# A change to a kernel

A Trainium2 kernel in Tile for eight cores. Each change is traced through the code before it is run; then its result is given, and at the end why.

## The inputs

From the reference program:

~~~python
D_MODEL = 2048
BATCH = 1
SEQ = 128
DEPTH = 1
DEC_BATCH = 1
DEC_SEQ = 256
PAST_LEN = 128
GRID_W = 64
HEAD_SIZE = 64
D_A = 2048
N_HEADS_A = D_A // HEAD_SIZE
D_B = 2048
R_DECAY = 96
R_ICLR = 96
N_DIR = 2
RMS_EPS = 1e-6
GN_EPS = HEAD_SIZE * 1e-5
N_SHIFTED = 3 * D_A + N_DIR * (R_DECAY + R_ICLR)
D_IN = N_SHIFTED + D_A + 4 * D_B + 2 * D_MODEL
kernel_name = "hybrid_rwkv7_shortconv_diffusion_step"
_drawn_inputs = setup_float32
def setup_float32(seed: int = 0) -> dict:
    key = jax.random.key(0)
    ks = jax.random.split(key, 26)
    f32 = jnp.float32
    def nrm(k, shape, s):
        return s * jax.random.normal(k, shape, f32)
    def uni(k, shape, lo, hi):
        return jax.random.uniform(k, shape, f32, lo, hi)
    L, H, N = DEPTH, N_HEADS_A, HEAD_SIZE
    return {
        "x_prompt": nrm(ks[0], (BATCH, SEQ, D_MODEL), 1.0),
        "x_sample": nrm(ks[1], (DEC_BATCH, DEC_SEQ, D_MODEL), 1.0),
        "state_wkv_fwd": nrm(ks[2], (DEC_BATCH, L, H, N, N), 0.5),
        "state_wkv_bwd": nrm(ks[3], (DEC_BATCH, L, H, N, N), 0.5),
        "c": nrm(ks[4], (DEC_BATCH, D_MODEL), 1.0),
        "c_ctx": nrm(ks[5], (D_MODEL,), 1.0),
        "ada_w": nrm(ks[6], (L, D_MODEL, 3 * D_MODEL), 0.5 * D_MODEL ** -0.5),
        "ada_b": nrm(ks[7], (L, 3 * D_MODEL), 0.02),
        "norm_g": 1.0 + nrm(ks[8], (L, D_MODEL), 0.02),
        "w_in": nrm(ks[9], (L, D_MODEL, D_IN), D_MODEL ** -0.5),
        "mu_prev": uni(ks[10], (L, N_SHIFTED), 0.0, 0.5),
        "mu_next": uni(ks[11], (L, N_SHIFTED), 0.0, 0.5),
        "w0": uni(ks[12], (L, N_DIR, D_A), -4.0, -0.5),
        "w2": nrm(ks[13], (L, N_DIR, R_DECAY, D_A), 0.3 * R_DECAY ** -0.5),
        "a0": nrm(ks[14], (L, N_DIR, D_A), 0.1),
        "a2": nrm(ks[15], (L, N_DIR, R_ICLR, D_A), R_ICLR ** -0.5),
        "k_k": 0.85 + nrm(ks[16], (L, D_A), 0.05),
        "k_a": 1.0 + nrm(ks[17], (L, D_A), 0.05),
        "r_k": nrm(ks[18], (L, H, N), 0.1),
        "lnx_g": 1.0 + nrm(ks[19], (L, D_A), 0.02),
        "lnx_b": nrm(ks[20], (L, D_A), 0.01),
        "conv_w": nrm(ks[21], (L, 3, D_B), 3 ** -0.5),
        "w_out_a": nrm(ks[22], (L, D_A, D_MODEL), D_A ** -0.5),
        "w_out_b": nrm(ks[23], (L, D_B, D_MODEL), D_B ** -0.5),
        "w_o": nrm(ks[24], (L, D_MODEL, D_MODEL), D_MODEL ** -0.5),
        "final_g": 1.0 + nrm(ks[25], (D_MODEL,), 0.02),
    }
def setup_float32(seed=0):
    import zlib
    import numpy as np
    out = dict(_drawn_inputs(seed))
    spreads = {}
    factors = {'state_wkv_fwd': 6.576,
     'state_wkv_bwd': 6.235,
     'lnx_g': 8.0,
     'lnx_b': 8.0,
     'final_g': 2.718}
    for name, (base, spread) in spreads.items():
        noise = np.random.default_rng([zlib.crc32(name.encode()), seed]).standard_normal(out[name].shape)
        drawn = base * np.exp(spread * noise) if base else spread * noise
        out[name] = __import__('jax').numpy.asarray(drawn.astype(out[name].dtype))
    for name, factor in factors.items():
        out[name] = (out[name] * factor).astype(out[name].dtype)
    return out
def setup_inputs():
    return {k: jnp.asarray(v).astype(jnp.bfloat16) for k, v in setup_float32(0).items()}
~~~

## The kernel

This version passes the check below. Parts that the changes do not touch are left out, as marked.

~~~python
import math
import ml_dtypes
import numpy as np
import concourse.bass as bass
from concourse import mybir
BF = mybir.dt.bfloat16
F32 = mybir.dt.float32
ALU = mybir.AluOpType
ACT = mybir.ActivationFunctionType
GROUPS = [list(range(8))]
AX = ("core_a", "core_b", "hbm")
D = 2048
DA = 2048
R_LORA = 96
N_SHIFT = 3 * DA + 4 * R_LORA
NP_T = 128
T = 384
TP = 388
HP = 392
GN_EPS = 64e-5
RMS_EPS = 1e-6
def input_shard_spec():
# ... lines 23 to 71 left out
    ident = np.eye(128, dtype=np.float32)
# ... lines 73 to 78 left out
        for hp in range(2):
# ... lines 80 to 87 left out
def kernel(tc, ins, outs):
    nc = tc.nc
    V, A, P, TE, SY = nc.vector, nc.scalar, nc.gpsimd, nc.tensor, nc.sync
    from contextlib import ExitStack
    es = ExitStack()
    with es:
        cst = es.enter_context(tc.sbuf_pool(name="cst", bufs=1))
        wp = es.enter_context(tc.sbuf_pool(name="wp", bufs=4))
        sb = es.enter_context(tc.sbuf_pool(name="sb", bufs=1))
        wk = es.enter_context(tc.sbuf_pool(name="wk", bufs=2))
        pz = es.enter_context(tc.psum_pool(name="pz", bufs=3))
        pw = es.enter_context(tc.psum_pool(name="pw", bufs=4))
        pt = es.enter_context(tc.psum_pool(name="pt", bufs=1))
        w_in = ins["w_in"]
        ada_w = ins["ada_w"]
        last_load = []
        def load_w(src_ap, name):
            t = wp.tile([128, 16, 256], BF, name="w", tag="w")
            last_load.append(SY.dma_start(out=t[:], in_=src_ap.rearrange("(k p) c -> p k c", p=128)))
            return t
        def load_in(col0, name):
            return load_w(w_in[0, :, bass.ds(pid * 256 + col0, 256)], name)
        c_np, m_np, s_np = _constants()
        ib = cst.tile([128, 256], BF, name="ib")
        crow = wk.tile([32, 128], BF, name="crow", tag="c", bufs=3)
        x_nat = sb.tile([128, 3, D], BF, name="x_nat", tag="A")
        SY.dma_start(out=crow[0:16, :], in_=ins["c_ctx"][:].rearrange("(a b) -> a b", b=128))
        A.dma_start(out=crow[16:32, :], in_=ins["c"][0, :].rearrange("(a b) -> a b", b=128))
        SY.dma_start(out=x_nat[:, 0, :], in_=ins["x_prompt"][0])
        SY.dma_start(out=x_nat[:, 1:3, :], in_=ins["x_sample"][0].rearrange("(t p) c -> p t c", p=128))
        pid = SY.partition_id()
        A.dma_start(out=ib[:], in_=nc.inline_tensor(c_np, name="cst_ident")[:])
        ident = ib[:, 0:128]
        bones = ib[:, 128:256]
        prow = wk.tile([128, 128], BF, name="prow", tag="c", bufs=3)
        prow2 = wk.tile([128, 128], BF, name="prow2", tag="c", bufs=3)
        P.memset(prow[:], 0.0)
        P.memset(prow2[:], 0.0)
        r0 = 0
        rows = {}
        def add_rows(dst, keys, ap, n):
            nonlocal r0
            SY.dma_start(out=dst[r0 : r0 + n, 0 : ap.shape[-1]], in_=ap)
            step = n // len(keys)
            for i, key in enumerate(keys):
                rows[key] = r0 + i * step
            r0 += n
        def vec(ap):
            return ap.rearrange("(a b) -> a b", b=128)
        add_rows(prow, ["ng"], vec(ins["norm_g"][0, :]), 16)
        for j in range(3):
            add_rows(prow, [f"adab{j}"], vec(ins["ada_b"][0, bass.ds(pid * 256 + j * D, 256)]), 2)
        early = r0
        aw_sh = load_w(ada_w[0, :, bass.ds(pid * 256, 256)], "aw0")
        aw_sc = load_w(ada_w[0, :, bass.ds(pid * 256 + D, 256)], "aw1")
        w_da = wk.tile([128, 16, 48], BF, name="w_da", tag="f", bufs=4)
        SY.dma_start(
            out=w_da[:],
            in_=w_in[0, :, bass.ds(pid * 48 + 3 * DA, 48)].rearrange("(k p) c -> p k c", p=128),
        )
        for g in range(3):
            add_rows(prow, [f"mup{g}"], vec(ins["mu_prev"][0, bass.ds(pid * 256 + g * DA, 256)]), 2)
            add_rows(prow, [f"mun{g}"], vec(ins["mu_next"][0, bass.ds(pid * 256 + g * DA, 256)]), 2)
        add_rows(prow, ["mupd"], ins["mu_prev"][:, bass.ds(pid * 48 + 3 * DA, 48)], 1)
        add_rows(prow, ["mund"], ins["mu_next"][:, bass.ds(pid * 48 + 3 * DA, 48)], 1)
        late = r0
        wz_k = load_in(DA, "wk")
        wz_r = load_in(0, "wr")
        held = last_load[-2:]
        w2t = cst.tile([48, 2, 2, 256], BF, name="w2t")
        a2t = cst.tile([48, 2, 2, 256], BF, name="a2t")
        for d in range(2):
            held.append(SY.dma_start(out=w2t[:, d], in_=ins["w2"][0, d].rearrange("(h p) c -> p h c", p=48)))
            held.append(SY.dma_start(out=a2t[:, d], in_=ins["a2"][0, d].rearrange("(h p) c -> p h c", p=48)))
        for d in range(2):
            add_rows(prow2, [f"w0{d}"], vec(ins["w0"][0, d, :]), 2)
            add_rows(prow2, [f"a0{d}"], vec(ins["a0"][0, d, :]), 2)
        add_rows(prow2, ["kk"], vec(ins["k_k"][0, :]), 2)
        add_rows(prow2, ["ka"], vec(ins["k_a"][0, :]), 2)
# ... lines 167 to 172 left out
        sel12 = cst.tile([12, 6, 128], BF, name="sel12")
        SY.dma_start(out=sel12[:].rearrange("p a f -> p (a f)"), in_=nc.inline_tensor(s_np, name="cst_sel")[:])
        wz_v = load_in(2 * DA, "wv")
        cm = cst.tile([128, 1216], BF, name="cm")
        SY.dma_start(out=cm[:], in_=nc.inline_tensor(m_np, name="cst_masks")[:])
        s0 = cst.tile([64, 2, 4, 64], BF, name="s0")
        SY.dma_start(out=s0[:, 0], in_=ins["state_wkv_fwd"][0, 0].rearrange("h i j -> i h j"))
        SY.dma_start(out=s0[:, 1], in_=ins["state_wkv_bwd"][0, 0].rearrange("h i j -> i h j"))
        scan_m = cst.tile([128, 390], F32, name="scan_m")
# ... lines 182 to 189 left out
        cols = cst.tile([128, 128], F32, name="cols")
        def transpose_cols(src, n, dst):
            ps = pt.tile([128, n], BF, name="ps_cols", tag="t")
            TE.transpose(ps[:], src, ident[0:n, 0:n])
            V.tensor_copy(dst, ps[:])
        ccol = cst.tile([128, 32], F32, name="ccol")
        transpose_cols(crow[:], 32, ccol[:])
        I32 = mybir.dt.int32
        def rsqrt(dst, x, shape, nm):
            y = wk.tile(shape, F32, name=nm + "_y", tag="rq_y")
            a = wk.tile(shape, F32, name=nm + "_a", tag="rq_a")
            V.tensor_scalar(y[:].bitcast(I32), x.bitcast(I32), -0.5, 1597463007.0, op0=ALU.mult, op1=ALU.add)
            for it in range(2):
                V.scalar_tensor_tensor(a[:], y[:], -0.5, y[:], op0=ALU.mult, op1=ALU.mult)
                V.tensor_tensor(a[:], a[:], x, op=ALU.mult)
                res = V.scalar_tensor_tensor(dst if it == 1 else y[:], a[:], 1.5, y[:], op0=ALU.add, op1=ALU.mult)
            return res
        cols1 = cst.tile([128, 64], F32, name="cols1")
        cols2 = cst.tile([128, 128], F32, name="cols2")
        def col(key, b=0):
            i = rows[key] + b
            return (cols1 if i < late else cols2)[:, i : i + 1]
        cth = cst.tile([128, 32], F32, name="cth")
        A.activation(cth[:], ccol[:], ACT.Tanh, scale=0.5)
        V.tensor_scalar(cth[:], cth[:], 0.5, 0.5, op0=ALU.mult, op1=ALU.add)
        csil = cst.tile([128, 2, 16], BF, name="csil")
        V.tensor_tensor(csil[:].rearrange("p a b -> p (a b)"), cth[:], ccol[:], op=ALU.mult)
        transpose_cols(prow[0:early, :], early, cols[:, 0:early])
        ps_mod = pt.tile([128, 8], F32, name="ps_mod", tag="t")
        def mod_mm(ms):
            for m in ms:
                w = aw_sh if m < 2 else aw_sc
                for k in range(16):
                    TE.matmul(ps_mod[:, 2 * m : 2 * m + 2], w[:, k, 128 * (m % 2) : 128 * (m % 2) + 128], csil[:, :, k], start=k == 0, stop=k == 15)
        def allgather(dst, src, pat):
            with tc.collective(replica_groups=GROUPS, shared_outs=[dst], sems=1) as cc:
                (recv,) = cc.sems
                n = cc.remote_dma_broadcast_einops(dst, src, remote_sem=recv, repeat=pat)
                cc.wait_inc(recv, n, acquire=[dst])
                trig = cc.last_trigger
            return getattr(trig, "ins", trig)
        hT = sb.tile([128, 16, HP], BF, name="hT", tag="H")
# ... lines 232 to 234 left out
        sqk = sb.tile([128, D], BF, name="sqk", tag="yaA")
        sqj = sb.tile([128, D], BF, name="sqj", tag="B")
        ssx = [cst.tile([128, 1 + j], F32, name=f"ssx{j}") for j in range(2)]
        rsx = [cst.tile([128, 1 + j], F32, name=f"rsx{j}") for j in range(2)]
        tok0 = (2, 132, 260)
        def x_rsqrt(j):
            V.tensor_scalar(rsx[j][:], ssx[j][:], 1.0 / D, RMS_EPS, op0=ALU.mult, op1=ALU.add)
            return rsqrt(rsx[j][:], rsx[j][:], [128, 1 + j], f"rx{j}")
        def x_scale(t, j):
            return V.tensor_scalar(x_nat[:, t, :], x_nat[:, t, :], rsx[j][:, t - j : t - j + 1], None, op0=ALU.mult)
# ... lines 245 to 249 left out
        tc.add_manual_dep(
# ... lines 251 to 258 left out
        def x_transpose(t, groups=(0, 1)):
            for g in groups:
                ps = pw.tile([128, 8, 128], BF, name="ps_xt", tag="w")
                for k in range(8):
                    kk = g * 8 + k
                    TE.transpose(ps[:, k, :], x_nat[:, t, kk * 128 : kk * 128 + 128], ident)
                dst = hT[:, g * 8 : g * 8 + 8, tok0[t] : tok0[t] + 128]
                if g % 2:
                    A.copy(dst, ps[:])
                else:
                    V.tensor_copy(dst, ps[:])
        order = ExitStack()
        order.enter_context(tc.manual_schedule(engines={mybir.EngineType.PE}))
# ... lines 272 to 277 left out
        mymod = cst.tile([128, 8], F32, name="mymod")
# ... lines 279 to 285 left out
        modall = cst.tile([128, 8, 8], F32, name="modall")
        mod_sent = allgather(modall[:], mymod[:], "R p f -> S p R f")
        g1 = cst.tile([128, 16, 2], F32, name="g1")
        V.tensor_scalar(g1[:].rearrange("p (r b) s -> p r (b s)", b=2), modall[:, :, 4:8], 1.0, None, op0=ALU.add)
        for late_load in held:
            tc.add_manual_dep(
# ... lines 292 to 307 left out
        def zmm(w, lo, n):
            ps = pz.tile([128, TP], F32, name="ps_z", tag="z")
            for k in range(16):
                TE.matmul(ps[0:n, :], w[:, k, lo : lo + n], hT[:, k, 1:389], start=k == 0, stop=k == 15)
            return ps
        def shifted(ps, n, c0, mp, mn, dst):
            t1 = wk.tile([128, 386], F32, name="sh1", tag="f", bufs=4)
            A.activation(t1[0:n], ps[0:n, 1:387], ACT.Copy, scale=c0)
            t2 = wk.tile([128, 386], F32, name="sh2", tag="f", bufs=4)
            V.scalar_tensor_tensor(t2[0:n], ps[0:n, 0:386], mp, t1[0:n], op0=ALU.mult, op1=ALU.add)
            V.scalar_tensor_tensor(dst[:, 0:128], ps[0:n, 2:130], mn, t2[0:n, 0:128], op0=ALU.mult, op1=ALU.add)
            V.scalar_tensor_tensor(dst[:, 128:384], ps[0:n, 132:388], mn, t2[0:n, 130:386], op0=ALU.mult, op1=ALU.add)
        transpose_cols(prow[0:late, :], late, cols1[:, 0:late])
        mu0 = cst.tile([128, 14], F32, name="mu0")
# ... lines 322 to 324 left out
        V.tensor_tensor(m03, mu_v[:, :, 0, :], mu_v[:, :, 1, :], op=ALU.add)
        V.tensor_tensor(mu0[:, 6:7], col("mupd"), col("mund"), op=ALU.add)
        V.tensor_scalar(mu0[:, 0:7], mu0[:, 0:7], -1.0, 1.0, op0=ALU.mult, op1=ALU.add)
        zda = sb.tile([48, T], BF, name="zda")
        ps = pz.tile([128, TP], F32, name="ps_z", tag="z")
        for k in range(16):
            TE.matmul(ps[0:48, :], w_da[:, k, :], hT[:, k, 1:389], start=k == 0, stop=k == 15)
        shifted(ps, 48, mu0[0:48, 6:7], cols1[0:48, rows["mupd"] : rows["mupd"] + 1], cols1[0:48, rows["mund"] : rows["mund"] + 1], zda[:])
        da_all = sb.tile([48, 8, T], BF, name="da_all", tag="Dd")
        allgather(da_all[:], zda[:], "R p f -> S p R f")
        zs = {"k": [], "r": [], "v": []}
        def z_unit(name, g, w, hp):
            ps = zmm(w, hp * 128, 128)
            t = sb.tile([128, T], BF, name=f"zs_{name}{hp}")
            shifted(ps, 128, mu0[:, 2 * g + hp : 2 * g + hp + 1], col(f"mup{g}", hp), col(f"mun{g}", hp), t[:])
            zs[name].append(t)
# ... lines 341 to 343 left out
        x_own = sb.tile([128, 3, 256], BF, name="x_own")
        xs_own = ins["x_sample"][0, :, bass.ds(pid * 256, 256)]
        SY.dma_start(out=x_own[:, 0, :], in_=ins["x_prompt"][0, :, bass.ds(pid * 256, 256)])
        SY.dma_start(out=x_own[:, 1, :], in_=xs_own[64:192])
        SY.dma_start(out=x_own[0:64, 2, :], in_=xs_own[0:64])
        SY.dma_start(out=x_own[64:128, 2, :], in_=xs_own[192:256])
# ... lines 350 to 359 left out
        def zgen(w, lo, n):
            ps = pz.tile([128, TP], F32, name="ps_z", tag="z")
            for k in range(16):
                TE.matmul(ps[0:n, :], w[:, k, lo : lo + n], hT[:, k, 1:389], start=k == 0, stop=k == 15)
                if k % 4 == 3 and k < 15:
                    yield
            return ps
        upad = []
        for hp in range(2):
            t = sb.tile([128, 396], BF, name=f"upad{hp}")
# ... lines 370 to 372 left out
        def pieces():
            yb = sb.tile([128, 2, T], BF, name="yb")
            for hp in range(2):
                lo = hp * 128
                px = yield from zgen(w_x, lo, 128)
                xb = wk.tile([128, TP], BF, name="xb", tag="c", bufs=3)
# ... lines 379 to 388 left out
                u1 = wk.tile([128, 392], F32, name="u1", tag="cu", bufs=1)
                A.activation(u1[:], upad[hp][:, 1:393], ACT.Copy, scale=col("cw1", hp))
                V.scalar_tensor_tensor(u1[:], upad[hp][:, 0:392], col("cw0", hp), u1[:], op0=ALU.mult, op1=ALU.add)
                u2 = wk.tile([128, 394], BF, name="u2", tag="c", bufs=3)
# ... lines 393 to 395 left out
                ub = wk.tile([128, T], BF, name="ub", tag="c", bufs=3)
# ... lines 397 to 405 left out
                tg = wk.tile([128, TP], BF, name="tg", tag="c", bufs=3)
                A.activation(tg[:], pg[:], ACT.Tanh, scale=0.5)
                sg = wk.tile([128, TP], BF, name="sg", tag="c", bufs=3)
# ... lines 409 to 412 left out
            yb_all = sb.tile([128, 8, 2 * T], BF, name="yb_all", tag="A")
            allgather(yb_all[:], yb[:].rearrange("p a b -> p (a b)"), "R p f -> S p R f")
            for hp in range(2):
                pg = yield from zgen(w_ga, hp * 128, 128)
                tg = wk.tile([128, TP], BF, name="tg", tag="c", bufs=3)
                A.activation(tg[:], pg[:], ACT.Tanh, scale=0.5)
                t = sb.tile([128, T], BF, name=f"sga{hp}")
# ... lines 420 to 423 left out
            for lst, w, nm in ((tmb, w_mb, "tmb"), (tma, w_ma, "tma")):
                for m in range(2):
                    pg = yield from zgen(w, m * 128, 128)
                    t = sb.tile([128, T], BF, name=f"{nm}{m}")
# ... lines 428 to 431 left out
            for m in range(2):
                ps = pz.tile([128, T], F32, name="ps_yb", tag="z")
# ... lines 434 to 437 left out
                t = sb.tile([128, T], BF, name=f"ybm{m}")
# ... lines 439 to 441 left out
        work = pieces()
        def fill(n):
            for _ in range(n):
                next(work, None)
        transpose_cols(prow2[0:r0, :], r0, cols2[:, 0:r0])
        z_unit("r", 0, wz_r, 0)
        hw0 = cst.tile([128, 8], F32, name="hw0")
        V.tensor_scalar(hw0[:], cols2[:, rows["w00"] : rows["w00"] + 8], 0.5, None, op0=ALU.mult)
        hka = cst.tile([128, 4], F32, name="hka")
        V.tensor_scalar(hka[:, 0:2], cols2[:, rows["ka"] : rows["ka"] + 2], 0.5, None, op0=ALU.mult)
        V.tensor_scalar(hka[:, 2:4], cols2[:, rows["ka"] : rows["ka"] + 2], -0.5, 1.0, op0=ALU.mult, op1=ALU.add)
        S_LW = -0.5 * math.exp(-0.5)
        AR, KT, BT, DC, KD = {}, {}, {}, {}, {}
        DCt = cst.tile([128, 2, 2, 6], F32, name="DCt")
        def low_rank(d, hp):
            hs = slice(hp * 128, hp * 128 + 128)
            ps = pw.tile([128, T], F32, name="ps_wl", tag="w")
            for h in range(2):
                TE.matmul(ps[:], w2t[:, d, h, hs], twd[:, 2 * d + h, :], start=h == 0, stop=h == 1)
            thw = wk.tile([128, T], BF, name="thw", tag="s", bufs=8)
            A.activation(thw[:], ps[:], ACT.Tanh, bias=hw0[:, 4 * d + hp : 4 * d + hp + 1], scale=0.5)
            ps = pw.tile([128, T], F32, name="ps_al", tag="w")
            for h in range(2):
                TE.matmul(ps[:], a2t[:, d, h, hs], da_all[:, 4 + 2 * d + h, :], start=h == 0, stop=h == 1)
            tha = wk.tile([128, T], BF, name="tha", tag="s", bufs=8)
            A.activation(tha[:], ps[:], ACT.Tanh, bias=hw0[:, 4 * d + 2 + hp : 4 * d + 3 + hp], scale=0.5)
            return thw, tha
        def prep(d, hp, thw, tha):
            lw = wk.tile([128, 6, 65], F32, name="lw", tag="f", bufs=4)
            P.memset(lw[:, :, 0:1], 0.0)
            P.tensor_scalar(lw[:, :, 1:65], thw[:].rearrange("p (c t) -> p c t", c=6), S_LW, S_LW, op0=ALU.mult, op1=ALU.add)
            pc = wk.tile([128, 6, 65], F32, name="pc", tag="f", bufs=4)
# ... lines 474 to 476 left out
            def ex(src, sign, nm):
                t = wk.tile([128, T], BF, name=nm, tag="s", bufs=8)
                A.activation(t[:].rearrange("p (c t) -> p c t", c=6), src, ACT.Exp, scale=sign)
                return t
# ... lines 481 to 484 left out
            gk = wk.tile([128, T], BF, name="gk", tag="s", bufs=8)
            P.tensor_scalar(gk[:], tha[:], hka[:, hp : hp + 1], hka[:, 2 + hp : 3 + hp], op0=ALU.mult, op1=ALU.add)
            kd = sb.tile([128, T], BF, name=f"kd{d}{hp}")
            V.tensor_tensor(kd[:], zs["k"][hp][:], gk[:], op=ALU.mult)
            KD[d, hp] = kd
            an = wk.tile([128, T], BF, name="an", tag="s", bufs=8)
            P.tensor_scalar(an[:], tha[:], -0.5, -0.5, op0=ALU.mult, op1=ALU.add)
            kka = wk.tile([128, T], BF, name="kka", tag="s", bufs=8)
            V.tensor_tensor(kka[:], nkk[hp][:], an[:], op=ALU.mult)
            ar = sb.tile([128, 2, T], BF, name=f"ar{d}{hp}")
            V.tensor_tensor(ar[:, 0, :], nkk[hp][:], ea[:], op=ALU.mult)
            V.tensor_tensor(ar[:, 1, :], zs["r"][hp][:], er[:], op=ALU.mult)
            kt = sb.tile([128, T], BF, name=f"kt{d}{hp}")
            V.tensor_tensor(kt[:], kd[:], ek[:], op=ALU.mult)
            bt = sb.tile([128, T], BF, name=f"bt{d}{hp}")
# ... lines 500 to 502 left out
        ps12 = pt.tile([128, 3, 2, 2], F32, name="ps_ss", tag="t")
        for hp in range(2):
            kx = sb.tile([128, T], BF, name=f"nkk{hp}")
            V.tensor_scalar(kx[:], zs["k"][hp][:], col("kk", hp), None, op0=ALU.mult)
            ksq = wk.tile([128, T], BF, name="ksq", tag="s", bufs=8)
# ... lines 508 to 511 left out
        x12 = cst.tile([128, 12], F32, name="x12")
        V.tensor_scalar(x12[:], ps12[:].rearrange("p a b c -> p (a b c)"), 1e-24, None, op0=ALU.max)
        y12 = cst.tile([128, 12], BF, name="y12")
        rsqrt(y12[:], x12[:], [128, 12], "rk")
        twd = sb.tile([48, 4, T], BF, name="twd", tag="mgA")
        A.activation(twd[:], da_all[:, 0:4, :], ACT.Tanh)
# ... lines 518 to 521 left out
        psr = pt.tile([12, 128], BF, name="ps_rt", tag="t")
        TE.transpose(psr[:], y12[:], ident)
        rnT = cst.tile([12, 128], BF, name="rnT")
        V.tensor_copy(rnT[:], psr[:])
        for hp in range(2):
            ps = pw.tile([128, T], F32, name="ps_rn", tag="w")
# ... lines 528 to 538 left out
        ps = pt.tile([128, 2, 2], F32, name="ps_gt", tag="t")
# ... lines 540 to 542 left out
        gcol = cst.tile([128, 6], BF, name="gcol")
        gadd = cst.tile([128, 2, 2], F32, name="gadd")
# ... lines 545 to 550 left out
        grow = cst.tile([128, 3, 256], BF, name="grow")
        for j in range(3):
            pr = pt.tile([128, 256], F32, name="ps_gr", tag="t")
            for m in range(2):
                i = 4 + m if j == 2 else 2 * m + j
                TE.matmul(pr[:, 128 * m : 128 * m + 128], gcol[:, i : i + 1].to_broadcast([128, 128]), ident, start=True, stop=True)
            A.copy(grow[:, j, :], pr[:])
            fill(2)
        vn = sb.tile([128, 3, 2, 128], BF, name="vn")
        ps = pw.tile([128, 6, 128], BF, name="ps_vn", tag="w")
# ... lines 561 to 566 left out
        for blk in range(3):
            ps = pw.tile([128, 8, 128], BF, name="ps_kb", tag="w")
# ... lines 569 to 573 left out
            t = sb.tile([128, 2, 2, 2, 128], BF, name=f"kbn{blk}")
            A.copy(t[:].rearrange("p a b c f -> p (a b c) f"), ps[:])
            kbn.append(t)
        def chunk_of(g, sig, e):
            d = (sig + e) % 2
            base, n = ((0, 2), (2, 4), (2, 4))[g]
            step = sig + (2 if g == 2 else 0)
            return d, base + (step if d == 0 else n - 1 - step)
        units = [(sig, q, hp, e) for sig in range(2) for q in range(2) for hp in range(2) for e in range(2)]
        def uslot(sig, q, hp):
            return sig * 4 + q * 2 + hp
        KS, BS, X2 = [], [], []
        inv_t = sb.tile([128, 12, 8, 64], BF, name="inv_t", tag="I")
        for g in range(3):
            ks = sb.tile([128, 8, 128], BF, name=f"ks{g}")
            bs = sb.tile([128, 8, 128], BF, name=f"bs{g}")
            x2 = inv_t[:, 4 * g + 1]
            for kind in range(3):
                wdt = 64 if kind == 2 else 128
                pss = [pw.tile([128, 2, 2, wdt], F32, name="ps_sc", tag="w") for q in range(2)]
# ... lines 594 to 607 left out
                for q in range(2):
# ... lines 609 to 611 left out
                    if kind < 2:
                        src = wk.tile([128, 2, 2, 128], BF, name="raw", tag="f", bufs=4)
# ... lines 614 to 621 left out
                fill(2 if kind == 1 else 1)
            KS.append(ks)
            BS.append(bs)
            X2.append(x2)
        def new_state(nm):
            t = wk.tile([128, 2, 128], BF, name=nm, tag=nm, bufs=1 if nm[2] == "0" else 2)
            P.memset(t[:], 0.0)
            return t
        zero_st = sb.tile([128, 2, 128], BF, name="zero_st")
        P.memset(zero_st[:], 0.0)
        sfin = sb.tile([128, 2, 2, 64], BF, name="sfin")
        sinit = {}
        pss = pt.tile([128, 4, 64], BF, name="ps_s0", tag="t")
        for d in range(2):
            for hp in range(2):
                TE.transpose(pss[:, 2 * d + hp, :], s0[:, d, 2 * hp : 2 * hp + 2, :].rearrange("i h j -> i (h j)"), ident[0:64, 0:64])
        for d in range(2):
            st = new_state(f"st1{d}")
            for q in range(2):
                qs = slice(64 * q, 64 * q + 64)
                dst = st[qs, :, qs]
                if d == 0:
                    V.tensor_copy(dst, pss[qs, 0:2, :])
                else:
                    V.tensor_tensor(dst, pss[qs, 2:4, :], DCt[qs, 1, :, 5:6].to_broadcast([64, 2, 64]), op=ALU.mult)
            sinit[d] = st
        def lev_mask(g, b, dst):
            (V if b == 1 or (b == 2 and g < 2) else P).tensor_tensor(
                dst.rearrange("p (s u) f -> p s u f", s=2),
                BS[g][:, :, 0:64].rearrange("p (s u) f -> p s u f", s=2),
                m_lev[b].unsqueeze(2).to_broadcast([128, 2, 4, 64]),
                op=ALU.mult,
            )
        def mm16(ps, lhs, rhs):
            for u in range(8):
                for e in range(2):
                    es_ = slice(64 * e, 64 * e + 64)
                    TE.matmul(ps[es_, u, :], lhs[es_, u, :], rhs[es_, u, :], start=True, stop=True)
        eyeb = eye64.unsqueeze(1).to_broadcast([128, 8, 64])
        X, Z = [None] * 3, [None] * 3
# ... lines 662 to 668 left out
        for b in (2, 4, 8, 16, 32):
            Y = [None] * 3
            for g in range(3):
                nb = wk.tile([128, 8, 64], BF, name="nb", tag="nb", bufs=3)
                lev_mask(g, b, nb[:])
                ps = pw.tile([128, 8, 64], F32, name="ps_y", tag="w")
                mm16(ps, nb, X[g])
                Y[g] = wk.tile([128, 8, 64], BF, name="yl", tag="yl", bufs=3)
                A.copy(Y[g][:], ps[:])
            fill(1)
            for g in range(3):
                psz = pw.tile([128, 8, 64], F32, name="ps_zl", tag="w")
                mm16(psz, Y[g], Z[g])
                if b < 32:
                    psx = pw.tile([128, 8, 64], F32, name="ps_xl", tag="w")
# ... lines 684 to 689 left out
                else:
                    Zn = sb.tile([128, 8, 64], BF, name=f"zt{g}")[:]
# ... lines 692 to 694 left out
        ZT = Z
        bon = []
        for hp in range(2):
            kds = wk.tile([128, T], BF, name="kds", tag="s", bufs=8)
            P.tensor_tensor(kds[:], KD[0, hp][:], KD[1, hp][:], op=ALU.add)
            rr = wk.tile([128, T], BF, name="rr", tag="s", bufs=8)
            P.tensor_scalar(rr[:], zs["r"][hp][:], col("rk", hp), None, op0=ALU.mult)
            pb = wk.tile([128, T], BF, name="pb", tag="s", bufs=8)
            P.tensor_tensor(pb[:], rr[:], kds[:], op=ALU.mult)
            ps = pw.tile([128, T], F32, name="ps_bo", tag="w")
            TE.matmul(ps[:], bones, pb[:], start=True, stop=True)
            t = sb.tile([128, T], BF, name=f"bon{hp}")
            V.tensor_tensor(t[:], ps[:], zs["v"][hp][:], op=ALU.mult)
            bon.append(t)
        def accumulate(*groups):
            n = len(groups[0])
            for i in range(n):
                for mms in groups:
                    o, l, r = mms[i]
                    TE.matmul(o, l, r, start=i == 0, stop=i == n - 1, skip_group_check=True)
        yacc = []
# ... lines 716 to 719 left out
        def step(g, i):
# ... lines 721 to 725 left out
            psx = pw.tile([128, 2, 2, 64], F32, name="ps_x", tag="w")
# ... lines 727 to 742 left out
            xx = wk.tile([128, 2, 2, 64], BF, name="xx", bufs=3)
            V.tensor_copy(xx[:], psx[:])
            yield
            psa = pw.tile([128, 2, 2, 64], F32, name="ps_sa", tag="w")
# ... lines 747 to 752 left out
            sa = wk.tile([128, 2, 2, 64], BF, name="sa", bufs=3)
            A.copy(sa[:], psa[:])
            yield
            if not last or g == 0:
                both, psts = [], []
                for e in range(2):
                    d, c = info[e]
                    es_ = slice(64 * e, 64 * e + 64)
                    pst = pw.tile([128, 2, 128], F32, name="ps_st", tag="w")
# ... lines 762 to 771 left out
                for e in range(2):
# ... lines 773 to 782 left out
                    else:
                        cn = c if d == 0 else c - 1
                        st = wk.tile([128, 2, 128], BF, name=f"st{g}{d}", tag=f"st{g}{d}", bufs=2 if g else 1)
# ... lines 786 to 792 left out
            psy = pw.tile([128, 2, 2, 64], F32, name="ps_yy", tag="w")
# ... lines 794 to 812 left out
            if i < half:
                ys = sb.tile([128, 2, 2, 64], F32, name=f"ys{g}{i}")
                A.copy(ys[:], psy[:])
                ysave.append(ys)
            else:
                ys = ysave[len(steps) - 1 - i]
                V.tensor_tensor(ys[:], psy[:], ys[:], op=ALU.add)
                yacc.append((ys, [c for _, c in info]))
        def flat(ap):
            return ap.rearrange("p r a b -> p r (a b)")
        SEG = ((0, 1), (3, 4), (2, 5))
        ya = [sb.tile([128, 2, 2, 64], BF, name=f"ya{i}") for i in range(3)]
        def seg_view(ap, seg):
            if seg == 2:
                return ap.rearrange("p (a b) -> p a b", b=192)[:, :, 128:192]
            lo = (0, 192)[seg]
            return ap[:, lo : lo + 128].rearrange("p (a b) -> p a b", b=64)
        def group_norm(ys, chunks):
            yv = ys[:].rearrange("p a b i -> p (a b) i")
            mu = wk.tile([128, 4], F32, name="mu")
            V.tensor_reduce(mu[:], yv, axis=mybir.AxisListType.X, op=ALU.add)
            V.tensor_scalar(mu[:], mu[:], 1.0 / 64, None, op0=ALU.mult)
            yc = wk.tile([128, 4, 64], F32, name="yc", tag="f", bufs=4)
            V.tensor_tensor(yc[:], yv, mu[:].unsqueeze(2).to_broadcast([128, 4, 64]), op=ALU.subtract)
            sq = wk.tile([128, 4, 64], F32, name="ysq", tag="f", bufs=4)
            A.activation(sq[:], yc[:], ACT.Square)
            var = wk.tile([128, 4], F32, name="var")
            V.tensor_reduce(var[:], sq[:], axis=mybir.AxisListType.X, op=ALU.add)
            V.tensor_scalar(var[:], var[:], 1.0 / 64, GN_EPS, op0=ALU.mult, op1=ALU.add)
            rsqrt(var[:], var[:], [128, 4], "rv")
            yn = wk.tile([128, 4, 64], BF, name="yn")
            V.tensor_tensor(yn[:], yc[:], var[:].unsqueeze(2).to_broadcast([128, 4, 64]), op=ALU.mult)
            return yn
        def gate_seg(yn, chunks):
            seg = SEG.index(tuple(sorted(chunks)))
            psn = pt.tile([128, 2, 128], BF, name="ps_yn", tag="t")
            for hp in range(2):
                TE.transpose(psn[:, hp, :], yn[:, 2 * hp : 2 * hp + 2, :].rearrange("p a i -> p (a i)"), ident)
            for hp in range(2):
                yl = wk.tile([128, 2, 64], BF, name="yl_")
                for e in range(2):
                    pos = SEG[seg].index(chunks[e])
                    A.activation(yl[:, pos, :], psn[:, hp, 64 * e : 64 * e + 64], ACT.Identity, bias=col("lb", hp), scale=col("lg", hp))
                V.tensor_tensor(yl[:], yl[:], seg_view(bon[hp][:], seg), op=ALU.add)
                V.scalar_tensor_tensor(ya[seg][:, hp], yl[:], 0.5, seg_view(sga[hp][:], seg), op0=ALU.mult, op1=ALU.mult)
            send(flat(ya_all[seg]), ya[seg][:].rearrange("p h a b -> p (h a b)"), more=seg == 0)
        W = 256 + 2
        U16 = mybir.dt.uint16
        ya_all = [sb.tile([128, 8, 2, 128], BF, name=f"ya_all{i}", tag=("yaA", "B", "C")[i])[:] for i in range(3)]
        mg_t = sb.tile([128, 2, 8, 2, 128], BF, name="mg_t", tag="Dd")
        mg_all = [sb.tile([128, 8, 2, 128], BF, name="mg_all0", tag="mgA")[:], mg_t[:, 0], mg_t[:, 1]]
        fin_all = sb.tile([128, 3, 8, W], BF, name="fin_all", tag="I")
        sf_all = sb.tile([128, 8, 256], BF, name="sf_all")
        exchange = []
        def send(dst, src, more=None):
            cc = exchange[1]
            sem = cc.sems[exchange[0]]
            n = cc.remote_dma_broadcast_einops(dst, src, remote_sem=sem, repeat="R p f -> S p R f")
            exchange.append((dst, n))
            if more:
                return
            cc.wait_inc(sem, sum(n for _, n in exchange[2:]), acquire=[d for d, _ in exchange[2:]])
            del exchange[2:]
            exchange[0] += 1
        def merge(seg):
            mg = sb.tile([128, 2, 2, 64], BF, name=f"mg{seg}")
            for m in range(2):
                ps = pz.tile([128, 2, 64], F32, name="ps_ya", tag="z")
                for k in range(16):
                    TE.matmul(ps[:].rearrange("p a b -> p (a b)"), w_oa[:, k, m * 128 : m * 128 + 128], ya_all[seg][:, k // 2, k % 2, :], start=k == 0, stop=k == 15)
                tt = wk.tile([128, 2, 64], F32, name="mgt", tag="f", bufs=4)
                V.scalar_tensor_tensor(tt[:], seg_view(tma[m][:], seg), 1.0, ps[:], op0=ALU.add, op1=ALU.mult)
                V.tensor_tensor(mg[:, m], tt[:], seg_view(ybm[m][:], seg), op=ALU.add)
            send(mg_all[seg].rearrange("p r a b -> p r (a b)"), mg[:].rearrange("p h a b -> p (h a b)"))
        def project(seg):
            fin = sb.tile([128, W], BF, name=f"fin{seg}")
            ps = pz.tile([128, 256], F32, name="ps_o", tag="z")
            for k in range(16):
                TE.matmul(ps[:], mg_all[seg][:, k // 2, k % 2, :], w_oo[:, k, :], start=k == 0, stop=k == 15)
            xr = wk.tile([128, 256], F32, name="xr", tag="f", bufs=4)
            V.tensor_tensor(xr[:], ps[:], grow[:, min(seg, 1), :], op=ALU.mult)
            V.tensor_tensor(xr[:], xr[:], x_own[:, seg, :], op=ALU.add)
            sqo = wk.tile([128, 256], BF, name="sqo", tag="s", bufs=8)
            A.activation(sqo[:], xr[:], ACT.Square, accum_out=fin[:, 256:258].bitcast(F32))
            V.tensor_tensor(fin[:, 0:256], xr[:], grow[:, 2, :], op=ALU.mult)
            send(fin_all[:, seg].bitcast(U16), fin[:].bitcast(U16), more=seg == 1)
        def finish(segs):
            n = len(segs)
            ss = slice(segs[0], segs[-1] + 1)
            tot = wk.tile([128, n], F32, name=f"tot{n}")
            part = fin_all[:, ss, :, 256:258].bitcast(F32).rearrange("p s r a -> p s (r a)")
            V.tensor_reduce(tot[:], part, axis=mybir.AxisListType.X, op=ALU.add)
            V.tensor_scalar(tot[:], tot[:], 1.0 / D, RMS_EPS, op0=ALU.mult, op1=ALU.add)
            rsqrt(tot[:], tot[:], [128, n], f"rt{n}")
            for seg in segs:
                of = fin_all[:, seg, :, 0:256]
                V.tensor_scalar(of, of, tot[:, seg - segs[0] : seg - segs[0] + 1], None, op0=ALU.mult)
                if seg < 2:
                    dst = outs[0][0] if seg == 0 else outs[1][0, 64:192, :]
                    SY.dma_start(out=dst.rearrange("p (r c) -> p r c", r=8), in_=of)
                else:
                    SY.dma_start(out=outs[1][0, 0:64, :].rearrange("p (r c) -> p r c", r=8), in_=of[0:64])
                    A.dma_start(out=outs[1][0, 192:256, :].rearrange("p (r c) -> p r c", r=8), in_=of[64:128])
        def states_out():
            psf = pt.tile([128, 2, 128], BF, name="ps_sf", tag="t")
            for d in range(2):
                for hp in range(2):
                    TE.transpose(psf[64 * d : 64 * d + 64, hp, :], sfin[:, d, hp, :], ident)
            sfo = sb.tile([128, 256], BF, name="sfo")
            A.copy(sfo[:], psf[:].rearrange("p a b -> p (a b)"))
            send(sf_all[:], sfo[:])
            for d in range(2):
                SY.dma_start(
                    out=outs[2 + d][0, 0].rearrange("h i j -> i h j"),
                    in_=sf_all[64 * d : 64 * d + 64].rearrange("p r (u j) -> p (r u) j", j=64),
                )
        def run(*gens, n=0):
            live = list(gens)
            while live:
                live = [g for g in live if next(g, 0) is None]
                fill(n)
        outs_a = [sf_all[:]] + [flat(t) for t in ya_all] + [flat(t) for t in mg_all]
        outs_a += [fin_all[:, i].bitcast(U16) for i in range(3)]
        with tc.collective(replica_groups=GROUPS, shared_outs=outs_a, sems=8) as cc:
# ... lines 937 to 950 left out
            next(s13)
            yn1 = group_norm(*yacc[1])
            fill(1)
            next(s13)
            gate_seg(yn0, yacc[0][1])
            next(s13)
            next(s13, None)
            states_out()
            yn2 = group_norm(*yacc[2])
            fill(1)
            gate_seg(yn1, yacc[1][1])
            fill(6)
            gate_seg(yn2, yacc[2][1])
            fill(100)
            for seg in range(3):
                merge(seg)
            for seg in range(3):
                project(seg)
        finish((0,))
        finish((1, 2))
        order.close()
~~~

## The check

Each version is built for the chip and then run in the instruction-level simulator with its race detector on. The run must end, and the outputs must be finite and agree with the reference within bounds. A version can fail by a data race, a semaphore race, a deadlock, NaN or inf, wrong values, a read of memory that it has not written, or a refusal by the build. The simulator fills memory that was never written with NaN and refuses most reads of bytes that still belong to an earlier tile. Tile gives a tile its slot at its first write; tiles of one tag take their slots in the order in which the code first writes them, while other ready work may be reordered; a deadlock over slots is found when the kernel is built. The race detector takes semaphore waits and drains, with what follows from them, as order. Queue order serves between TensorE's matmuls and transposes, except in the row-tile case below; on another engine it does not order a compute instruction's write after an earlier compute instruction's read, whatever the distance. It also counts as data races, when nothing orders them, two engines on one PSUM bank and 32-partition quadrant, reads included; two matmuls from different row tiles of one tiling mode into one bank and quadrant; and two Pool instructions in which different Q7 cores both read or both write the same 16 partitions, the cores being counted from each operand's start partition. A wait on an engine's compute instruction covers its earlier compute instructions. Most reads of SBUF or PSUM bytes last written under another tensor's name are refused, padding included.

## Change 1, to the kernel above

~~~diff
--- before.py
+++ after.py
@@ -127,7 +127,7 @@
         rows = {}
         def add_rows(dst, keys, ap, n):
             nonlocal r0
-            SY.dma_start(out=dst[r0 : r0 + n, 0 : ap.shape[-1]], in_=ap)
+            (P if dst is prow2 else SY).dma_start(out=dst[r0 : r0 + n, 0 : ap.shape[-1]], in_=ap)
             step = n // len(keys)
             for i, key in enumerate(keys):
                 rows[key] = r0 + i * step
@@ -140,25 +140,33 @@
         early = r0
         aw_sh = load_w(ada_w[0, :, bass.ds(pid * 256, 256)], "aw0")
         aw_sc = load_w(ada_w[0, :, bass.ds(pid * 256 + D, 256)], "aw1")
-        w_da = wk.tile([128, 16, 48], BF, name="w_da", tag="f", bufs=4)
+        w_da = sb.tile([128, 16, 112], BF, name="w_da", tag="C")
+        P.memset(w_da[:, :, 48:64], 0.0)
         SY.dma_start(
-            out=w_da[:],
+            out=w_da[:, :, 0:48],
             in_=w_in[0, :, bass.ds(pid * 48 + 3 * DA, 48)].rearrange("(k p) c -> p k c", p=128),
         )
+        P.tensor_copy(w_da[:, :, 64:112], w_da[:, :, 0:48])
+        wz_k = wp.tile([128, 16, 256], BF, name="w", tag="w")
+        wk_src = w_in[0, :, bass.ds(pid * 256 + DA, 256)].rearrange("(k p) c -> p k c", p=128)
+        SY.dma_start(out=wz_k[:, 0:8], in_=wk_src[:, 0:8])
+        held = [SY.dma_start(out=wz_k[:, 8:16], in_=wk_src[:, 8:16])]
         for g in range(3):
             add_rows(prow, [f"mup{g}"], vec(ins["mu_prev"][0, bass.ds(pid * 256 + g * DA, 256)]), 2)
             add_rows(prow, [f"mun{g}"], vec(ins["mu_next"][0, bass.ds(pid * 256 + g * DA, 256)]), 2)
+        SY.dma_start(out=prow[r0 : r0 + 1, 64:112], in_=ins["mu_prev"][:, bass.ds(pid * 48 + 3 * DA, 48)])
         add_rows(prow, ["mupd"], ins["mu_prev"][:, bass.ds(pid * 48 + 3 * DA, 48)], 1)
+        SY.dma_start(out=prow[r0 : r0 + 1, 64:112], in_=ins["mu_next"][:, bass.ds(pid * 48 + 3 * DA, 48)])
         add_rows(prow, ["mund"], ins["mu_next"][:, bass.ds(pid * 48 + 3 * DA, 48)], 1)
         late = r0
-        wz_k = load_in(DA, "wk")
         wz_r = load_in(0, "wr")
-        held = last_load[-2:]
-        w2t = cst.tile([48, 2, 2, 256], BF, name="w2t")
-        a2t = cst.tile([48, 2, 2, 256], BF, name="a2t")
-        for d in range(2):
-            held.append(SY.dma_start(out=w2t[:, d], in_=ins["w2"][0, d].rearrange("(h p) c -> p h c", p=48)))
-            held.append(SY.dma_start(out=a2t[:, d], in_=ins["a2"][0, d].rearrange("(h p) c -> p h c", p=48)))
+        held.append(last_load[-1])
+        w2t = cst.tile([112, 2, 256], BF, name="w2t")
+        a2t = cst.tile([112, 2, 256], BF, name="a2t")
+        for t, nm in ((w2t, "w2"), (a2t, "a2")):
+            P.memset(t[:], 0.0)
+            for h in range(2):
+                held.append(SY.dma_start(out=t[64 * h : 64 * h + 48], in_=ins[nm][0, :, 48 * h : 48 * h + 48, :].rearrange("d p c -> p d c")))
         for d in range(2):
             add_rows(prow2, [f"w0{d}"], vec(ins["w0"][0, d, :]), 2)
             add_rows(prow2, [f"a0{d}"], vec(ins["a0"][0, d, :]), 2)
@@ -325,13 +333,15 @@
         V.tensor_tensor(m03, mu_v[:, :, 0, :], mu_v[:, :, 1, :], op=ALU.add)
         V.tensor_tensor(mu0[:, 6:7], col("mupd"), col("mund"), op=ALU.add)
         V.tensor_scalar(mu0[:, 0:7], mu0[:, 0:7], -1.0, 1.0, op0=ALU.mult, op1=ALU.add)
-        zda = sb.tile([48, T], BF, name="zda")
-        ps = pz.tile([128, TP], F32, name="ps_z", tag="z")
-        for k in range(16):
-            TE.matmul(ps[0:48, :], w_da[:, k, :], hT[:, k, 1:389], start=k == 0, stop=k == 15)
-        shifted(ps, 48, mu0[0:48, 6:7], cols1[0:48, rows["mupd"] : rows["mupd"] + 1], cols1[0:48, rows["mund"] : rows["mund"] + 1], zda[:])
-        da_all = sb.tile([48, 8, T], BF, name="da_all", tag="Dd")
-        allgather(da_all[:], zda[:], "R p f -> S p R f")
+        zda = sb.tile([112, T], BF, name="zda")
+        ps = zmm(w_da, 0, 112)
+        shifted(ps, 112, mu0[0:112, 6:7], cols1[0:112, rows["mupd"] : rows["mupd"] + 1], cols1[0:112, rows["mund"] : rows["mund"] + 1], zda[:])
+        da_all = sb.tile([112, 9, T], BF, name="da_all", tag="Dd")
+        da_lo, da_hi = da_all[0:64, 1:9, :], da_all[64:112, 0:8, :]
+        with tc.collective(replica_groups=GROUPS, shared_outs=[da_lo, da_hi], sems=2) as cc:
+            for sem, dst, src in zip(cc.sems, (da_lo, da_hi), (zda[0:64, :], zda[64:112, :])):
+                n = cc.remote_dma_broadcast_einops(dst, src, remote_sem=sem, repeat="R p f -> S p R f")
+                cc.wait_inc(sem, n, acquire=[dst])
         zs = {"k": [], "r": [], "v": []}
         def z_unit(name, g, w, hp):
             ps = zmm(w, hp * 128, 128)
@@ -456,13 +466,11 @@
         def low_rank(d, hp):
             hs = slice(hp * 128, hp * 128 + 128)
             ps = pw.tile([128, T], F32, name="ps_wl", tag="w")
-            for h in range(2):
-                TE.matmul(ps[:], w2t[:, d, h, hs], twd[:, 2 * d + h, :], start=h == 0, stop=h == 1)
+            TE.matmul(ps[:], w2t[:, d, hs], twd[:, d, :], start=True, stop=True)
             thw = wk.tile([128, T], BF, name="thw", tag="s", bufs=8)
             A.activation(thw[:], ps[:], ACT.Tanh, bias=hw0[:, 4 * d + hp : 4 * d + hp + 1], scale=0.5)
             ps = pw.tile([128, T], F32, name="ps_al", tag="w")
-            for h in range(2):
-                TE.matmul(ps[:], a2t[:, d, h, hs], da_all[:, 4 + 2 * d + h, :], start=h == 0, stop=h == 1)
+            TE.matmul(ps[:], a2t[:, d, hs], da_all[:, 5 + 2 * d, :], start=True, stop=True)
             tha = wk.tile([128, T], BF, name="tha", tag="s", bufs=8)
             A.activation(tha[:], ps[:], ACT.Tanh, bias=hw0[:, 4 * d + 2 + hp : 4 * d + 3 + hp], scale=0.5)
             return thw, tha
@@ -513,8 +521,8 @@
         V.tensor_scalar(x12[:], ps12[:].rearrange("p a b c -> p (a b c)"), 1e-24, None, op0=ALU.max)
         y12 = cst.tile([128, 12], BF, name="y12")
         rsqrt(y12[:], x12[:], [128, 12], "rk")
-        twd = sb.tile([48, 4, T], BF, name="twd", tag="mgA")
-        A.activation(twd[:], da_all[:, 0:4, :], ACT.Tanh)
+        twd = sb.tile([112, 2, T], BF, name="twd", tag="mgA")
+        A.activation(twd[:], da_all[:, 1:5:2, :], ACT.Tanh)
         z_unit("r", 0, wz_r, 1)
         lr = [None] * 4
         lr[0] = low_rank(0, 0)
@@ -556,6 +564,28 @@
                 TE.matmul(pr[:, 128 * m : 128 * m + 128], gcol[:, i : i + 1].to_broadcast([128, 128]), ident, start=True, stop=True)
             A.copy(grow[:, j, :], pr[:])
             fill(2)
+        def new_state(nm):
+            t = wk.tile([128, 2, 128], BF, name=nm, tag=nm, bufs=1 if nm[2] == "0" else 2)
+            P.memset(t[:], 0.0)
+            return t
+        zero_st = sb.tile([128, 2, 128], BF, name="zero_st")
+        P.memset(zero_st[:], 0.0)
+        sfin = sb.tile([128, 2, 2, 64], BF, name="sfin")
+        sinit = {}
+        pss = pt.tile([128, 4, 64], BF, name="ps_s0", tag="t")
+        for d in range(2):
+            for hp in range(2):
+                TE.transpose(pss[:, 2 * d + hp, :], s0[:, d, 2 * hp : 2 * hp + 2, :].rearrange("i h j -> i (h j)"), ident[0:64, 0:64])
+        for d in range(2):
+            st = new_state(f"st1{d}")
+            for q in range(2):
+                qs = slice(64 * q, 64 * q + 64)
+                dst = st[qs, :, qs]
+                if d == 0:
+                    V.tensor_copy(dst, pss[qs, 0:2, :])
+                else:
+                    V.tensor_tensor(dst, pss[qs, 2:4, :], DCt[qs, 1, :, 5:6].to_broadcast([64, 2, 64]), op=ALU.mult)
+            sinit[d] = st
         vn = sb.tile([128, 3, 2, 128], BF, name="vn")
         ps = pw.tile([128, 6, 128], BF, name="ps_vn", tag="w")
         for blk in range(3):
@@ -623,28 +653,6 @@
             KS.append(ks)
             BS.append(bs)
             X2.append(x2)
-        def new_state(nm):
-            t = wk.tile([128, 2, 128], BF, name=nm, tag=nm, bufs=1 if nm[2] == "0" else 2)
-            P.memset(t[:], 0.0)
-            return t
-        zero_st = sb.tile([128, 2, 128], BF, name="zero_st")
-        P.memset(zero_st[:], 0.0)
-        sfin = sb.tile([128, 2, 2, 64], BF, name="sfin")
-        sinit = {}
-        pss = pt.tile([128, 4, 64], BF, name="ps_s0", tag="t")
-        for d in range(2):
-            for hp in range(2):
-                TE.transpose(pss[:, 2 * d + hp, :], s0[:, d, 2 * hp : 2 * hp + 2, :].rearrange("i h j -> i (h j)"), ident[0:64, 0:64])
-        for d in range(2):
-            st = new_state(f"st1{d}")
-            for q in range(2):
-                qs = slice(64 * q, 64 * q + 64)
-                dst = st[qs, :, qs]
-                if d == 0:
-                    V.tensor_copy(dst, pss[qs, 0:2, :])
-                else:
-                    V.tensor_tensor(dst, pss[qs, 2:4, :], DCt[qs, 1, :, 5:6].to_broadcast([64, 2, 64]), op=ALU.mult)
-            sinit[d] = st
         def lev_mask(g, b, dst):
             (V if b == 1 or (b == 2 and g < 2) else P).tensor_tensor(
                 dst.rearrange("p (s u) f -> p s u f", s=2),
@@ -895,18 +903,21 @@
             sqo = wk.tile([128, 256], BF, name="sqo", tag="s", bufs=8)
             A.activation(sqo[:], xr[:], ACT.Square, accum_out=fin[:, 256:258].bitcast(F32))
             V.tensor_tensor(fin[:, 0:256], xr[:], grow[:, 2, :], op=ALU.mult)
-            send(fin_all[:, seg].bitcast(U16), fin[:].bitcast(U16), more=seg == 1)
+            send(fin_all[:, seg].bitcast(U16), fin[:].bitcast(U16))
         def finish(segs):
             n = len(segs)
             ss = slice(segs[0], segs[-1] + 1)
-            tot = wk.tile([128, n], F32, name=f"tot{n}")
+            tot = wk.tile([128, n], F32, name=f"tot{segs[0]}")
             part = fin_all[:, ss, :, 256:258].bitcast(F32).rearrange("p s r a -> p s (r a)")
             V.tensor_reduce(tot[:], part, axis=mybir.AxisListType.X, op=ALU.add)
             V.tensor_scalar(tot[:], tot[:], 1.0 / D, RMS_EPS, op0=ALU.mult, op1=ALU.add)
-            rsqrt(tot[:], tot[:], [128, n], f"rt{n}")
+            rsqrt(tot[:], tot[:], [128, n], f"rt{segs[0]}")
             for seg in segs:
                 of = fin_all[:, seg, :, 0:256]
-                V.tensor_scalar(of, of, tot[:, seg - segs[0] : seg - segs[0] + 1], None, op0=ALU.mult)
+                if seg == 0:
+                    A.activation(of, of, ACT.Copy, scale=tot[:])
+                else:
+                    V.tensor_scalar(of, of, tot[:], None, op0=ALU.mult)
                 if seg < 2:
                     dst = outs[0][0] if seg == 0 else outs[1][0, 64:192, :]
                     SY.dma_start(out=dst.rearrange("p (r c) -> p r c", r=8), in_=of)
@@ -920,7 +931,8 @@
                     TE.transpose(psf[64 * d : 64 * d + 64, hp, :], sfin[:, d, hp, :], ident)
             sfo = sb.tile([128, 256], BF, name="sfo")
             A.copy(sfo[:], psf[:].rearrange("p a b -> p (a b)"))
-            send(sf_all[:], sfo[:])
+            send(sf_all[:], sfo[:], more=True)
+        def states_store():
             for d in range(2):
                 SY.dma_start(
                     out=outs[2 + d][0, 0].rearrange("h i j -> i h j"),
@@ -952,14 +964,17 @@
             yn1 = group_norm(*yacc[1])
             fill(1)
             next(s13)
-            gate_seg(yn0, yacc[0][1])
+            fill(1)
             next(s13)
             next(s13, None)
+            yn2 = group_norm(*yacc[2])
+            gate_seg(yn0, yacc[0][1])
+            fill(1)
             states_out()
-            yn2 = group_norm(*yacc[2])
-            fill(1)
+            fill(2)
             gate_seg(yn1, yacc[1][1])
-            fill(6)
+            states_store()
+            fill(4)
             gate_seg(yn2, yacc[2][1])
             fill(100)
             for seg in range(3):
@@ -967,5 +982,6 @@
             for seg in range(3):
                 project(seg)
         finish((0,))
-        finish((1, 2))
+        finish((1,))
+        finish((2,))
         order.close()
~~~

### Trace

1. Hunks, in order.
 - `add_rows`: `prow2` rows move to the Pool DMA queue.
 - Loads: `w_da` becomes [128,16,112] in `sb` tag "C", with a Pool memset and copy. `wz_k` is loaded in halves and only the second is in `held`. Second mu copies go to `prow[r0, 64:112]`. `w2t`/`a2t` become [112,2,256].
 - `zda` becomes [112,T], `da_all` [112,9,T] in tag "Dd", with two broadcasts on two semaphores.
 - `low_rank` makes one matmul of K=112 instead of two. `twd` becomes [112,2,T].
 - The `new_state`/`pss` block moves ahead of `vn`.
 - `project` sends every segment alone; `finish` runs per segment; `tot` and rsqrt names change; segment 0 is scaled on ScalarE.
 - `states_out` sends with `more=True`; the store becomes `states_store`.
 - The tail reorders fills, `group_norm(*yacc[2])` and the gates.

2. Are all columns of `w_da` written before `zmm(w_da, 0, 112)` reads them? The DMA writes 0:48, the memset 48:64, the Pool copy 64:112: all 112. Each Pool operand starts at partition 0, so each core touches its own partitions. The copy reads DMA data, a dependency that Tile tracks. The matmul has lhsT [128,112] and output `ps[0:112, :]`, 388 fp32 = 1552 B, inside one 2 KiB bank.

3. Does tag "C" make trouble? `w_da` takes 16·112·2 = 3584 B; `ya_all[2]` takes 8·2·128·2 = 4096 B, so the slot does not grow. `ya_all[2]` is acquired long after the last `w_da` matmul. In tag "f" the largest tile remains `lw`, 1560 B.

4. Do partitions 48 to 111 carry correct mu values? At "mupd" the extra DMA writes `prow[r0, 64:112]` before `add_rows` advances `r0`, so both copies lie in one row; the same holds for "mund". Columns 48:64 of that row stay zero from `P.memset(prow[:], 0.0)`. After the transpose, `cols1[64:112]` repeats `cols1[0:48]` and 48:64 is 0. `mu0[:, 6:7]` is computed on all 128 partitions. Thus `zda[64:112]` equals `zda[0:48]`, and `zda[48:64]` is 0, since its weights are zero.

5. Are the gathered slots paired correctly? `da_lo = da_all[0:64, 1:9]` puts rank r into slot r+1; `da_hi = da_all[64:112, 0:8]` puts rank r into slot r. Slot s holds rank s-1 below and rank s above. The old code used ranks 2d+h for `twd`: d=0 needs ranks 0,1, slot 1; d=1 needs 2,3, slot 3; `1:5:2` gives 1 and 3. For `a2t`, ranks 4,5 are slot 5 and 6,7 are slot 7: `5 + 2 * d`. The holes, `da_all[0:64, 0]` and `da_all[64:112, 8]`, lie in slots never read. `twd` and `da_all` partitions 48:64 come from `da_lo` as zeros.

6. Do the weights match? `t[64*h : 64*h+48]` gets `ins[nm][0, :, 48*h : 48*h+48, :]` as [48,2,256]: partition 64h+p holds row 48h+p, which was `w2t[p, d, h]`. The memset fills 48:64 with 0. The K=112 product is therefore the same 96-term sum. Moving and stationary operands both start at partition 0. A single matmul with `start=True, stop=True` opens and closes the group.

7. Can the two-part collective block or share counts? Each core sends lo on its first semaphore, waits, then sends hi on its second. All lo sends precede any lo wait, so no circle between cores arises. Each semaphore has one transfer's count, `acquire=[dst]`, and the regions are disjoint partitions. `da_all` is 9·384·2 = 6912 B; `mg_t`, the tag's other tile, is 8192 B.

8. Does splitting `wz_k` disturb `held`? `wp` has four slots: aw0, aw1, wk, wr, exactly four before any release. `held.append(last_load[-1])` takes the `wr` load just made. The held half now sits in the code before the mu rows, but what leads to `mod_sent` reads only `prow[0:early]`, and the unheld loads are free to be scheduled ahead. The dependency calls are partly left out, and no printed line indexes `last_load` elsewhere. For the `prow2` rows the printed sources use no `pid`; the rows in the left-out part cannot be checked.

9. Is anything read too early in the moved block? It reads `s0` (loaded much earlier) and `DCt[qs, 1, :, 5:6]`. The `prep` calls are left out; `KT`, `BT` feed the transposes near `ps_kb`, and `vn` just before is only a transpose of v, so a call ahead of `grow` is the natural reading. For tag "t" the order becomes `ps_gr` three times, then `pss`; the copies of `pss` depend on Pool memsets and `DCt` only, not on later TensorE work. `eye64`, `lev_mask` and the score loop use nothing from the block.

10. Exchange semaphores: does `sems=8` still suffice? Stream 1 visits {2,5}, {3,4}, {4,3}, {5,2}; its second half appends {3,4} then {2,5}, while group 0 gives {0,1}. So `yacc[0]` is seg 0 and has `more=True`. Now: ya0, sf and ya1 share index 0; ya2 is 1; mg 2, 3, 4; fin 5, 6, 7. Eight are used, the last is 7. Before: ya0+sf 0, ya1 1, ya2 2, mg 3–5, fin0 6, fin1+2 7, also eight.

11. Is `sf_all` stored before it arrives? `states_store()` follows `gate_seg(yn1, ...)`, whose send has `more=False`; its `wait_inc` sums three counts and acquires ya0, `sf_all` and ya1. The read stands after that acquire.

12. A slot question: `yn` has `wk`'s two buffers, and `group_norm(*yacc[2])` now stands before `gate_seg(yn0, ...)`. Does the third `yn` wait for ever? Its write needs `yn0`'s slot, released after the two transposes `TE.transpose(psn[:, hp, :], yn[...]...)`. Those need `yn0` and the "t" bank, and TensorE's fixed order has before them only s13's and the fill's work, none needing `yn2`. Even if VectorE stalls at the `yn2` write, the release comes from TensorE. `yc` and `ysq` use "f" with four slots, and gate 0 uses none of them. No cycle forms.

13. Do the changed fills starve a list? Before gate 0 there is one more `fill(1)` than earlier, so `sga` is at least as complete; gate 1 also comes later in the fill count. `fill(100)` still finishes before `merge`.

14. `finish`: `A.activation(of, of, ACT.Copy, scale=tot[:])` has a [128,1] fp32 scale, a per-partition pointer operand that the Trainium skill's ScalarE page allows, with SBUF operands elementwise in place. The reduce of `part` for `(1,)` is [128,1,8] into [128,1]. In each call `tot[:]` has one column, so the scalar is right. Each segment has its own acquired wait. The added `tot` tag is a few bytes per buffer.

15. Weighing: no certain fault was met. The riskiest new access is the mixed-rank read `da_all[:, 1:5:2, :]`, closed by the `da_lo`/`da_hi` offsets and both acquires; next is `yn`'s third slot, closed by TensorE's independent transposes. What remains is the left-out `prep` calls and `prow2` rows. The forecast is a pass.

Verdict before the run: it passes the check (chance of passing: 84 in 100).

### Result

The version passed the check.

## Why change 1 passed

A near version failed with a data race:

~~~text
concourse.bass_interp.WorkerRaceCondition: Worker process crashed during simulation: 1 (exit code 1), 2 (exit code 1), 3 (exit code 1), 4 (exit code 1), 5 (exit code 1), 7 (exit code 1), 8 (exit code 1)
Worker 1 raised bass_rust.RaceCondition: Multi-core race on sf_all_2220: prior op issued by core 0, current op issued by core 0 (detected on core 0)
READ(sf_all_2220) without proper synchronization with prior op WRITE(sf_all_2220) that updates collective_4_88 to 4, but this READ only waited on collective_4_88 >= 0. The current op is SDMA packets on HWDGE queue of SP (qSPDynamicHW) engines 0,1,2,3,4,5,6,7,8,9,10,11,12,13,14,15 (#47 on engine 0).
[cut]
~~~

From that version to this one:

~~~diff
--- before.py
+++ after.py
@@ -933,4 +933,5 @@
             A.copy(sfo[:], psf[:].rearrange("p a b -> p (a b)"))
             send(sf_all[:], sfo[:], more=True)
+        def states_store():
             for d in range(2):
                 SY.dma_start(
@@ -973,4 +974,5 @@
             fill(2)
             gate_seg(yn1, yacc[1][1])
+            states_store()
             fill(4)
             gate_seg(yn2, yacc[2][1])
~~~

The easiest place to break is the store of the gathered final states. `states_out` now ends in `send(sf_all[:], sfo[:], more=True)`, and with `more` set `send` returns before `cc.wait_inc`. At that point no count has been declared for `sf_all`, so a read placed there has nothing to wait for.

The near version is exactly that: without `def states_store():`, the loop of `SY.dma_start(... in_=sf_all[...])` runs inside `states_out`, right after the open send. Its message fits: the READ of `sf_all_2220` on the SP queue "only waited on collective_4_88 >= 0", while the prior WRITE updates that semaphore to 4.

The rule is a settled fact of the tools: `cc.wait_inc`, as this kernel calls it, executes nothing by itself, and later accesses of the buffers in `acquire=` wait for the count. Here `states_store()` stands after `gate_seg(yn1, yacc[1][1])`. Its `more=seg == 0` is false for segment 1, so that send declares the sum over first gate, states and second gate and acquires all three buffers, `sf_all` among them. The store then waits.

In the kernel before the change the same loop was safe because `send(sf_all[:], sfo[:])` had no `more` and declared its count before the store.

The trace in hindsight. The forecast was right. Step 11 decided it, and the near version's message confirms it; step 10's recount of semaphore indices 0 to 7 holds.

Step 7 is false in "waits, then sends hi": here `cc.wait_inc` only declares a count and holds neither an engine nor the hi send; later accesses of `da_lo` or `da_hi` wait. Step 9's "depend on Pool memsets and `DCt` only" is false: the copies also read `pss`, written by the four `TE.transpose` calls just above them.

Steps 8 and 9 rested on left-out lines (the rest of the `prow2` rows, the `prep` calls), and step 10's order of `yacc` partly so. The simulator pass settles those doubts for the simulator; the chip was not run.

To carry over. When several sends are merged under one later `wait_inc`, check that every read of each gathered buffer stands in the code after the call that declares the count and lists that buffer in `acquire=`.
